# A change to a kernel

A Trainium2 kernel in Tile. Each change is traced through the code before it is run; then its result is given, and at the end why.

## The inputs

From the reference program:

~~~python
D_MODEL = 1024
BATCH = 1
SEQ = 256
DEPTH = 2
N_MIXERS = 2
POOL_WINDOWS = (2, 4, 8, 16)
N_POOL_GROUPS = len(POOL_WINDOWS)
POOL_GROUP_DIM = D_MODEL // N_POOL_GROUPS
HEAD_DIM = 64
N_HEADS = D_MODEL // HEAD_DIM
DIL_CONFIGS = ((128, 1), (512, 4), (2048, 16))
N_DIL_GROUPS = len(DIL_CONFIGS)
ATTN_WIDTH = N_HEADS * HEAD_DIM
QKV_WIDTH = N_DIL_GROUPS * 3 * ATTN_WIDTH
D_FF = 2816
MACARON_WEIGHT = 0.5
ALPHA = (2.0 * DEPTH) ** 0.25
BETA = (8.0 * DEPTH) ** -0.25
LN_EPS = 1e-5
MASK_VALUE = -1e30
kernel_name = "hybrid_pool_dilated_attn_macaron_deepnorm"
_drawn_inputs = setup_inputs
def setup_inputs(seed: int = 0) -> dict:
    key = jax.random.key(seed)
    ks = jax.random.split(key, 16)
    n_pool = (DEPTH + 1) // 2
    n_attn = DEPTH // 2
    f32 = jnp.float32
    def nrm(k, shape, scale):
        return jax.random.normal(k, shape, f32) * scale
    return {
        "x": jax.random.normal(ks[0], (BATCH, SEQ, D_MODEL), f32),
        "ffn1_w_gate": nrm(ks[1], (DEPTH, D_MODEL, D_FF), D_MODEL ** -0.5),
        "ffn1_w_up": nrm(ks[2], (DEPTH, D_MODEL, D_FF), D_MODEL ** -0.5),
        "ffn1_w_down": nrm(ks[3], (DEPTH, D_FF, D_MODEL), BETA * D_FF ** -0.5),
        "ffn2_w_gate": nrm(ks[4], (DEPTH, D_MODEL, D_FF), D_MODEL ** -0.5),
        "ffn2_w_up": nrm(ks[5], (DEPTH, D_MODEL, D_FF), D_MODEL ** -0.5),
        "ffn2_w_down": nrm(ks[6], (DEPTH, D_FF, D_MODEL), BETA * D_FF ** -0.5),
        "ln_gain": 1.0 + nrm(ks[7], (DEPTH, 3, D_MODEL), 0.02),
        "ln_bias": nrm(ks[8], (DEPTH, 3, D_MODEL), 0.02),
        "pool_w_in": nrm(ks[9], (n_pool, D_MODEL, D_MODEL), D_MODEL ** -0.5),
        "pool_w_group": nrm(ks[10], (n_pool, N_POOL_GROUPS, POOL_GROUP_DIM, POOL_GROUP_DIM),
                            POOL_GROUP_DIM ** -0.5),
        "pool_scale": 1.0 + nrm(ks[11], (n_pool, D_MODEL), 0.1),
        "pool_w_out": nrm(ks[12], (n_pool, D_MODEL, D_MODEL), BETA * D_MODEL ** -0.5),
        "attn_w_qkv": nrm(ks[13], (n_attn, D_MODEL, QKV_WIDTH), D_MODEL ** -0.5),
        "attn_w_out": nrm(ks[14], (n_attn, ATTN_WIDTH, D_MODEL), BETA * ATTN_WIDTH ** -0.5),
    }
def setup_inputs(seed=0):
    import zlib
    import numpy as np
    out = dict(_drawn_inputs(seed))
    spreads = {}
    factors = {}
    for name, (base, spread) in spreads.items():
        noise = np.random.default_rng([zlib.crc32(name.encode()), seed]).standard_normal(out[name].shape)
        drawn = base * np.exp(spread * noise) if base else spread * noise
        out[name] = jnp.asarray(drawn.astype(out[name].dtype))
    for name, factor in factors.items():
        out[name] = (out[name] * factor).astype(out[name].dtype)
    return out
~~~

## The kernel

This version passes the check below.

~~~python
import math
from contextlib import ExitStack, contextmanager
import numpy as np
import concourse.bass as bass
import concourse.tile as tile
from concourse import mybir
from concourse._compat import with_exitstack
F32 = mybir.dt.float32
F32R = mybir.dt.float32r
AF = mybir.ActivationFunctionType
ALU = mybir.AluOpType
AX = mybir.AxisListType
PSUM = bass.MemoryType.PSUM
P = 128
D = 1024
S = 256
DEPTH = 2
KT = D // P
D_FF = 2816
NFF = D_FF // P
N_HEADS = 16
HEAD_DIM = 64
N_GROUPS = 3
N_PAIRS = N_HEADS // 2
POOL_WINDOWS = (2, 4, 8, 16)
ALPHA = (2.0 * DEPTH) ** 0.25
LN_EPS = 1e-5
QSCALE = HEAD_DIM ** -0.5
FAR = 1e31
N_TOKEN_MAJOR = 3
N_HELD = 6
N_RAW = 3
AT_PROJ = (KT, KT + 1)
N_EARLY = 0
def _alibi(h):
    return 2.0 ** (-8.0 * (h + 1) / (N_GROUPS * N_HEADS))
@with_exitstack
def tile_trunk(ctx: ExitStack, tc: tile.TileContext, x, x_t, ffn_gu, ffn_d, ln_p, pool_in, pool_group,
               pool_scale, pool_out, attn_qk, attn_v, attn_out, ident_c, dist_c, qscale_c,
               window_c, out):
    nc = tc.nc
    const = ctx.enter_context(tc.tile_pool(name="const", bufs=1))
    wpool = ctx.enter_context(tc.tile_pool(name="wpool", bufs=4))
    xpool = ctx.enter_context(tc.tile_pool(name="xpool", bufs=1))
    lnpool = ctx.enter_context(tc.tile_pool(name="lnpool", bufs=2))
    small = ctx.enter_context(tc.tile_pool(name="small", bufs=4))
    psum = ctx.enter_context(tc.tile_pool(name="psum", bufs=2, space=PSUM))
    def bank(tag):
        return psum.tile([P, 512], F32, tag=tag, name=tag, bufs=4 if tag == "acc" else 2)
    def banks():
        return [bank("acc") for _ in range(2)]
    ident = const.tile([P, P], F32, name="ident")
    neg_half = const.tile([P, 1], F32, name="neg_half")
    nc.vector.memset(neg_half, -0.5)
    def split(hi, lo, src, scale=None):
        if scale is None:
            return (nc.scalar.copy(out=hi, in_=src),
                    nc.vector.tensor_tensor(out=lo, in0=src, in1=hi.bitcast(F32), op=ALU.subtract))
        return (nc.scalar.activation(out=hi, in_=src, func=AF.Copy, scale=scale),
                nc.vector.scalar_tensor_tensor(out=lo, in0=src, scalar=scale, in1=hi.bitcast(F32),
                                               op0=ALU.mult, op1=ALU.subtract))
    @contextmanager
    def behind(instructions):
        with ExitStack() as bctx:
            for ins in instructions or ():
                bctx.enter_context(tc.issue_after(ins.ins))
            yield
    def load_unit(src, pool=None, tag="w", n=2048, cuts=1):
        pool = pool or wpool
        both = pool.tile([P, 2, 2048], F32R, tag=tag, name=tag)
        hi, lo = both[:, 0], both[:, 1]
        half = n // 2
        for i in range(2):
            raw = wpool.tile([P, 1024], F32, tag="raw", name="raw", bufs=N_RAW)
            for j in range(cuts):
                r = slice(j * half // cuts, (j + 1) * half // cuts)
                s = slice(i * half + r.start, i * half + r.stop)
                nc.sync.dma_start(out=raw[:, r], in_=src[:, s])
                split(hi[:, s], lo[:, s], raw[:, r])
        return hi, lo
    def mm3(o, lhs, rhs, first, last):
        (lh, ll), (rh, rl) = lhs, rhs
        nc.tensor.matmul(o, lhsT=lh, rhs=rh, start=first, stop=False)
        nc.tensor.matmul(o, lhsT=lh, rhs=rl, start=False, stop=False)
        nc.tensor.matmul(o, lhsT=ll, rhs=rh, start=False, stop=last)
    def ln_params(i):
        gb = lnpool.tile([P, 2, D], F32, tag="gb", name="gb", bufs=1)
        nc.sync.dma_start(out=gb, in_=ln_p[i:i + 1].broadcast_to([P, 2, D]))
        return gb
    def new_xT():
        return (xpool.tile([P, KT, S], F32R, tag="xTh", name="xTh"),
                xpool.tile([P, KT, S], F32R, tag="xTl", name="xTl"))
    def transpose_x(y, xT, tt, b):
        ts = slice(tt * P, (tt + 1) * P)
        bs = slice(b * 4, (b + 1) * 4)
        tr = bank("tr").rearrange("p (k t) -> p k t", k=4)
        for k in range(4):
            c = b * 4 + k
            nc.tensor.transpose(tr[:, k, :], y[:, c * P:(c + 1) * P], ident)
        return split(xT[0][:, bs, ts], xT[1][:, bs, ts], tr)
    def layer_norm(acc, weight, before, gb):
        y = lnpool.tile([P, D], F32, tag="y", name="y", bufs=4)
        least = min(a.shape[1] for a in acc)
        stats = small.tile([P, 4, 6], F32, tag="stats", name="stats", bufs=2)
        pieces = []
        at = 0
        for a in acc:
            s = slice(at, at + a.shape[1])
            pieces.append(s)
            nc.vector.scalar_tensor_tensor(out=y[:, s], in0=before[:, s], scalar=ALPHA / weight, in1=a,
                                           op0=ALU.mult, op1=ALU.add)
            for c in range(s.start, s.stop, least):
                nc.vector.bn_stats(out=stats[:, c // least, :], in_=y[:, c:c + least])
            at = s.stop
        mv = small.tile([P, 2], F32, tag="mv", name="mv")
        nc.vector.bn_aggr(out=mv, in_=stats[:, :D // least])
        ve = small.tile([P, 1], F32, tag="ve", name="ve")
        nc.vector.tensor_scalar_add(ve, mv[:, 1:2], LN_EPS / weight ** 2)
        rstd = small.tile([P, 1], F32, tag="rstd", name="rstd")
        nc.gpsimd.tensor_tensor(out=rstd, in0=ve, in1=neg_half, op=ALU.pow)
        for s in pieces:
            nc.vector.scalar_tensor_tensor(out=y[:, s], in0=y[:, s], scalar=mv[:, 0:1], in1=gb[:, 0, s],
                                           op0=ALU.subtract, op1=ALU.mult)
        for s in pieces:
            nc.vector.scalar_tensor_tensor(out=y[:, s], in0=y[:, s], scalar=rstd, in1=gb[:, 1, s],
                                           op0=ALU.mult, op1=ALU.add)
        return y, pieces
    def finish(steps, weight, before, gb, at, prefetch, early):
        xT = new_xT()
        ahead = [load() for load in prefetch[:early]]
        run = steps(0)
        acc = next(run)
        for _ in run:
            pass
        ys = [layer_norm(acc, weight, before[0], gb)[0]]
        ahead += [load() for load in prefetch[early:]]
        run = steps(1)
        acc = next(run)
        for n, _ in enumerate(run):
            for b in range(2):
                if n == at[b]:
                    transpose_x(ys[0], xT, 0, b)
        ys.append(layer_norm(acc, weight, before[1], gb)[0])
        return xT, ys, [lambda b=b: transpose_x(ys[1], xT, 1, b) for b in range(2)], ahead
    def finish_last(steps, weight, before, gb):
        for tt in range(2):
            run = steps(tt)
            acc = next(run)
            for _ in run:
                pass
            y, pieces = layer_norm(acc, weight, before[tt], gb)
            for s in pieces:
                nc.sync.dma_start(out=out[tt * P:(tt + 1) * P, s], in_=y[:, s])
    def ffn_pools():
        fctx = ExitStack()
        return fctx, [fctx.enter_context(tc.tile_pool(name=n, bufs=b, reuse_waits="tile"))
                      for n, b in (("hpool", 2), ("dpool", 3))]
    def ffn_first(i, *pool):
        return [lambda f=f: load_unit(ffn_gu[i, f], *pool) for f in range(N_TOKEN_MAJOR)]
    def ffn(i, n_ln, xT, ys, second, pools, units=None, prefetch=None):
        first, last = units is None, prefetch is None
        fctx, (hpool, dpool) = pools
        with fctx:
            last_place = fctx.enter_context(tc.tile_pool(name="dlast", bufs=1, side="right", reuse_waits="tile"))
            xh, xl = xT
            hT = {}
            dw = {}
            ends = None
            n_major = 0 if first else N_TOKEN_MAJOR
            def gate(ps_g, ps_u, out):
                nc.scalar.activation(out=out, in_=ps_g, func=AF.Silu)
                nc.vector.tensor_tensor(out=out, in0=out, in1=ps_u, op=ALU.mult)
            def down_unit(f):
                if f % 2 == 1:
                    with behind(ends):
                        dw[f // 2] = load_unit(ffn_d[i, f // 2], last_place if f // 2 % 4 == 0 else dpool, "d")
            if n_major:
                hmh = hpool.tile([P, n_major, S], F32R, name="hmh", bufs=1)
                hml = hpool.tile([P, n_major, S], F32R, name="hml", bufs=1)
                for f in range(n_major):
                    hT[f] = (hmh[:, f], hml[:, f])
                hm = [hpool.tile([P, n_major * P], F32, tag="hm", name="hm") for _ in range(2)]
                def major(tt, f):
                    ts = slice(tt * P, (tt + 1) * P)
                    wh, wl = units[f]
                    ps = bank("mm")
                    for k in range(KT):
                        ks = slice(k * 256, (k + 1) * 256)
                        mm3(ps[:, :256], (xh[:, k, ts], xl[:, k, ts]), (wh[:, ks], wl[:, ks]),
                            k == 0, k == KT - 1)
                    gate(ps[:, :P], ps[:, P:2 * P], hm[tt][:, f * P:(f + 1) * P])
                def major_T(tt):
                    tr = bank("tr")[:, :n_major * P]
                    for f in range(n_major):
                        fs = slice(f * P, (f + 1) * P)
                        nc.tensor.transpose(tr[:, fs], hm[tt][:, fs], ident)
                    ts = slice(tt * P, (tt + 1) * P)
                    split(hmh[:, :, ts], hml[:, :, ts], tr.rearrange("p (f t) -> p f t", f=n_major))
                for f in range(n_major):
                    major(0, f)
                    if f == n_major - 2:
                        second[0]()
                        ends = second[1]()
                for f in range(n_major):
                    major(1, f)
                    if f == 0:
                        major_T(0)
            acc = [banks() for _ in range(2)]
            if last:
                acc[1] = [acc[1][0], acc[1][1][:, :256], bank("tr")[:, :256]]
            def down(f, tt, j):
                hh, hl = hT[f]
                wh, wl = dw[f // 2]
                ts = slice(tt * P, (tt + 1) * P)
                n = acc[tt][j].shape[1]
                at = (f % 2) * D + sum(a.shape[1] for a in acc[tt][:j])
                mm3(acc[tt][j], (hh[:, ts], hl[:, ts]), (wh[:, at:at + n], wl[:, at:at + n]), f == 0, f == NFF - 1)
            done = 0
            for f in range(NFF):
                if f >= n_major:
                    if first and f == 0:
                        wh, wl = load_first(xT)
                    else:
                        with behind(ends):
                            wh, wl = load_unit(ffn_gu[i, f], cuts=2 if first and f == 1 else 1)
                    whv = wh.rearrange("p (k m n) -> p k m n", k=KT, m=2)
                    wlv = wl.rearrange("p (k m n) -> p k m n", k=KT, m=2)
                    if first and f == 0:
                        parts = [bank("mm")[:, :S] for _ in range(2)]
                        order = [(m, k) for k in range(KT) for m in range(2)]
                    else:
                        ps = bank("mm")
                        parts = [ps[:, :S], ps[:, S:]]
                        order = [(m, k) for m in range(2) for k in range(KT)]
                    for m, k in order:
                        mm3(parts[m], (whv[:, k, m], wlv[:, k, m]), (xh[:, k], xl[:, k]), k == 0, k == KT - 1)
                        if n_major and f == n_major and (m, k) == (1, KT // 2 - 1):
                            major_T(1)
                    hT[f] = (hpool.tile([P, S], F32R, tag="hTh", name="hTh", bufs=N_HELD + 1),
                             hpool.tile([P, S], F32R, tag="hTl", name="hTl", bufs=N_HELD + 1))
                    h = hpool.tile([P, S], F32, tag="h", name="h")
                    gate(*parts, h)
                    split(hT[f][0], hT[f][1], h)
                down_unit(f)
                if f == 6:
                    gb = ln_params(n_ln)
                    if first:
                        load_x(ys)
                while n_major <= f and done < min(f, NFF - N_HELD):
                    for tt in range(2):
                        for j in range(len(acc[tt])):
                            down(done, tt, j)
                    done += 1
            def steps(tt):
                yield acc[tt]
                for j in range(len(acc[tt])):
                    for f in range(NFF - N_HELD, NFF):
                        down(f, tt, j)
                        yield
            if last:
                return finish_last(steps, 0.5, ys, gb)
            return finish(steps, 0.5, ys, gb, (N_HELD, N_HELD + 1), prefetch, len(prefetch))
    def project_out(units, lhs, i, ys, early, prefetch):
        w = [load_unit(units[u]) for u in range(4)]
        gb = ln_params(i)
        def steps(tt):
            ts = slice(tt * P, (tt + 1) * P)
            acc = banks()
            yield acc
            for ks in ([range(early), range(early, KT)] if tt == 0 else [range(KT)]):
                for j in range(2):
                    for k in ks:
                        wh, wl = w[k // 2]
                        lh, ll = lhs[k]
                        s = slice((k % 2) * D + j * 512, (k % 2) * D + (j + 1) * 512)
                        mm3(acc[j], (lh[:, ts], ll[:, ts]), (wh[:, s], wl[:, s]), k == 0, k == KT - 1)
                        yield
        return finish(steps, 1.0, ys, gb, AT_PROJ, prefetch, N_EARLY)
    def pool_mixer(xT, second, w):
        yctx = ExitStack()
        yp = yctx.enter_context(tc.tile_pool(name="yp", bufs=1, side="right", reuse_waits="tile"))
        yT = [(yp.tile([P, S], F32R, name=f"yTh{e}"), yp.tile([P, S], F32R, name=f"yTl{e}")) for e in range(KT)]
        with ExitStack() as pctx:
            pp = pctx.enter_context(tc.tile_pool(name="pp", bufs=1, reuse_waits="tile"))
            xh, xl = xT
            uh = pp.tile([P, 2, D], F32R, name="uh")
            ul = pp.tile([P, 2, D], F32R, name="ul")
            for tt in range(2):
                ts = slice(tt * P, (tt + 1) * P)
                acc = banks()
                for j in range(2):
                    for k in range(KT):
                        wh, wl = w[k // 2]
                        s = slice((k % 2) * D + j * 512, (k % 2) * D + (j + 1) * 512)
                        mm3(acc[j], (xh[:, k, ts], xl[:, k, ts]), (wh[:, s], wl[:, s]), k == 0, k == KT - 1)
                        if tt == 0 and j == 1 and k in (1, 2):
                            second[k - 1]()
                    s = slice(j * 512, (j + 1) * 512)
                    split(uh[:, tt, s], ul[:, tt, s], acc[j])
            scale = pp.tile([P, KT], F32, name="scale")
            nc.sync.dma_start(out=scale, in_=pool_scale)
            win = load_unit(window_c)
            gw = [t.rearrange("p (g c e) -> p g c e", g=4, c=2) for t in load_unit(pool_group)]
            def pooled(g):
                ps = bank("mm")
                for c in range(2):
                    cs = slice((2 * g + c) * P, (2 * g + c + 1) * P)
                    for tt in range(2):
                        ws = slice((4 * tt + g) * S, (4 * tt + g + 1) * S)
                        mm3(ps[:, c * S:(c + 1) * S], (uh[:, tt, cs], ul[:, tt, cs]),
                            (win[0][:, ws], win[1][:, ws]), tt == 0, tt == 1)
                mh = pp.tile([P, 2 * S], F32R, tag="mh", name="mh", bufs=2)
                ml = pp.tile([P, 2 * S], F32R, tag="ml", name="ml", bufs=2)
                split(mh, ml, ps)
                return mh, ml
            def grouped(g, m):
                ps = bank("tr")
                for e in range(2):
                    es = slice(e * P, (e + 1) * P)
                    for c in range(2):
                        cs = slice(c * S, (c + 1) * S)
                        mm3(ps[:, e * S:(e + 1) * S], (gw[0][:, g, c, es], gw[1][:, g, c, es]),
                            (m[0][:, cs], m[1][:, cs]), c == 0, c == 1)
                ks = [2 * g + e for e in range(2)]
                for e, k in enumerate(ks):
                    nc.scalar.activation(out=yT[k][0], in_=ps[:, e * S:(e + 1) * S], func=AF.Copy,
                                         scale=scale[:, k:k + 1])
                for e, k in enumerate(ks):
                    nc.vector.scalar_tensor_tensor(out=yT[k][1], in0=ps[:, e * S:(e + 1) * S],
                                                   scalar=scale[:, k:k + 1], in1=yT[k][0].bitcast(F32),
                                                   op0=ALU.mult, op1=ALU.subtract)
            before = None
            for g in range(4):
                now = pooled(g)
                if before is not None:
                    grouped(g - 1, before)
                before = now
            grouped(3, before)
        return yctx, yT
    def attn_v_units(p):
        return [load_unit(attn_v[p, n], n=1536) for n in range(2)]
    def attention(xT, second, ahead):
        octx = ExitStack()
        op = octx.enter_context(tc.tile_pool(name="op", bufs=1, side="right", reuse_waits="tile"))
        oT = [(op.tile([P, S], F32R, name=f"oTh{p}"), op.tile([P, S], F32R, name=f"oTl{p}")) for p in range(N_PAIRS)]
        with ExitStack() as actx:
            ap = actx.enter_context(tc.tile_pool(name="ap", bufs=2, reuse_waits="tile"))
            xh, xl = xT
            dist = ap.tile([P, 2, 512], F32, name="dist", bufs=1)
            nc.sync.dma_start(out=dist, in_=dist_c)
            qscale = ap.tile([P, N_PAIRS], F32, name="qscale", bufs=1)
            nc.sync.dma_start(out=qscale, in_=qscale_c)
            NKB = 4
            kbs = []
            for n in range(NKB):
                kb = (ap.tile([P, 2, S], F32R, name=f"kbh{n}", bufs=1),
                      ap.tile([P, 2, S], F32R, name=f"kbl{n}", bufs=1))
                for t in kb:
                    nc.gpsimd.memset(t[0:64, 1, :].bitcast(F32), 0.0)
                    nc.gpsimd.memset(t[64:128, 0, :].bitcast(F32), 0.0)
                kbs.append(kb)
            v12s = []
            for n in range(2):
                t = ap.tile([P, 2, 2, 2, P], F32, name=f"v12_{n}", bufs=1)
                nc.gpsimd.memset(t[:, :, :, :, 64:128], 0.0)
                v12s.append(t)
            v0s = {}
            def values(p, wv, tt):
                v12 = v12s[p % 2]
                ts = slice(tt * P, (tt + 1) * P)
                ps = bank("mm")
                for k in range(KT):
                    wh, wl = wv[k // 4]
                    ks = slice((k % 4) * 384, (k % 4 + 1) * 384)
                    mm3(ps[:, :384], (xh[:, k, ts], xl[:, k, ts]), (wh[:, ks], wl[:, ks]), k == 0, k == KT - 1)
                v = ap.tile([P, 2, 2, 64], F32R, tag="v0", name="v0", bufs=4)
                split(v[:, :, 0, :], v[:, :, 1, :], ps[:, :P].rearrange("p (h e) -> p h e", h=2))
                v0s[p, tt] = v
                for g in range(2):
                    nc.scalar.copy(out=v12[:, tt, g, :, 0:64],
                                   in_=ps[:, P + g * P:P + (g + 1) * P].rearrange("p (h e) -> p h e", h=2))
            values(0, ahead[0], 0)
            values(1, ahead[1], 0)
            second[0]()
            second[1]()
            values(0, ahead[0], 1)
            values(1, ahead[1], 1)
            for p in range(N_PAIRS):
                if p > 1:
                    wv = attn_v_units(p)
                    for tt in range(2):
                        values(p, wv, tt)
                v0 = [v0s[p, tt] for tt in range(2)]
                v12 = v12s[p % 2]
                qs, ks_ = [], []
                for g in range(N_GROUPS):
                    wh, wl = load_unit(attn_qk[p, g])
                    whv = wh.rearrange("p (k m n) -> p k m n", k=KT, m=2)
                    wlv = wl.rearrange("p (k m n) -> p k m n", k=KT, m=2)
                    ps = [bank("mm"), bank("acc")]
                    for m in range(2):
                        for k in range(KT):
                            mm3(ps[m][:, :S], (whv[:, k, m], wlv[:, k, m]),
                                (xh[:, k], xl[:, k]), k == 0, k == KT - 1)
                        if m == 0:
                            q = (ap.tile([P, S], F32R, tag="qh", name="qh", bufs=4),
                                 ap.tile([P, S], F32R, tag="ql", name="ql", bufs=4))
                            split(q[0], q[1], ps[0][:, :S], scale=qscale[:, p:p + 1])
                    kb = kbs[(p * N_GROUPS + g) % NKB]
                    rows = [slice(h * 64, (h + 1) * 64) for h in range(2)]
                    for h, r in enumerate(rows):
                        nc.scalar.copy(out=kb[0][r, h, :], in_=ps[1][r, :S])
                    for h, r in enumerate(rows):
                        nc.vector.tensor_tensor(out=kb[1][r, h, :], in0=ps[1][r, :S],
                                                in1=kb[0][r, h, :].bitcast(F32), op=ALU.subtract)
                    qs.append(q)
                    ks_.append(kb)
                ph = [(ap.tile([P, 2, S], F32R, tag="ph", name="ph", bufs=3),
                       ap.tile([P, 2, S], F32R, tag="pl", name="pl", bufs=3),
                       ap.tile([P, 2, 2, P], F32, tag="p12", name="p12", bufs=3)) for _ in range(2)]
                for tt in range(2):
                    ts = slice(tt * P, (tt + 1) * P)
                    sc = banks()
                    sb = sc[1].rearrange("p (h g k) -> p h g k", h=2, g=2)
                    mm3(sc[0], (qs[0][0][:, ts], qs[0][1][:, ts]),
                        tuple(t.rearrange("p h k -> p (h k)") for t in ks_[0]), True, True)
                    for g in (1, 2):
                        mm3(sb[:, :, g - 1, :], (qs[g][0][:, ts], qs[g][1][:, ts]),
                            tuple(t[:, :, ts] for t in ks_[g]), True, True)
                    for h in range(2):
                        s = ap.tile([P, 512], F32, tag="s", name="s", bufs=4)
                        nm = FAR * 1e3
                        for b in range(2):
                            least = small.tile([P, 1], F32, tag="nm", name="nm", bufs=8)
                            bs = slice(b * 256, (b + 1) * 256)
                            nc.vector.tensor_tensor_reduce(
                                out=s[:, bs], in0=dist[:, tt, bs], in1=sc[b][:, h * 256:(h + 1) * 256],
                                scale=_alibi(2 * p + h), scalar=nm, op0=ALU.add, op1=ALU.min, accum_out=least)
                            nm = least
                        total = small.tile([P, 1], F32, tag="total", name="total")
                        nc.scalar.activation(out=s, in_=s, func=AF.Exp, bias=nm, scale=-1.0, accum_out=total)
                        inv = small.tile([P, 1], F32, tag="inv", name="inv")
                        nc.vector.reciprocal(out=inv, in_=total)
                        nc.vector.tensor_scalar_mul(s, s, inv)
                        tr = bank("tr").rearrange("p (n q) -> p n q", n=4)
                        for n in range(4):
                            nc.tensor.transpose(tr[:, n, :], s[:, n * P:(n + 1) * P], ident)
                        split(ph[h][0][:, :, ts], ph[h][1][:, :, ts], tr[:, 0:2, :])
                        nc.scalar.copy(out=ph[h][2][:, tt], in_=tr[:, 2:4, :])
                of = ap.tile([P, S], F32, tag="of", name="of")
                o = bank("tr").rearrange("p (h q) -> p h q", h=2)
                for h in range(2):
                    n = 0
                    for kt in range(2):
                        for part in range(2):
                            nc.tensor.matmul(o[:, h, :], lhsT=v0[kt][:, h].rearrange("p a e -> p (a e)"),
                                             rhs=ph[h][part][:, kt, :], start=n == 0, stop=False)
                            n += 1
                    for tt in range(2):
                        for g in range(2):
                            nc.tensor.matmul(o[:, h, tt * P:(tt + 1) * P], lhsT=v12[:, tt, g, h, :],
                                             rhs=ph[h][2][:, tt, g, :], start=False, stop=(tt, g) == (1, 1))
                rest = ap.tile([64, 2, S], F32, tag="rest", name="rest")
                nc.scalar.copy(out=rest, in_=o[64:128])
                for h in range(2):
                    nc.vector.tensor_tensor(out=of[h * 64:(h + 1) * 64, :], in0=o[0:64, h, :], in1=rest[:, h, :], op=ALU.add)
                split(oT[p][0], oT[p][1], of)
        return octx, oT
    def load_first(xT):
        both = wpool.tile([P, 2, 2048], F32R, tag="w", name="w")
        hi, lo = both[:, 0], both[:, 1]
        raw_x = [lnpool.tile([P, D], F32, tag="y", name="y", bufs=4) for _ in range(2)]
        raw_w = [wpool.tile([P, 1024], F32, tag="raw", name="raw", bufs=N_RAW) for _ in range(2)]
        at = 0
        for ks in (1, 1, 2, 2, 2):
            n = ks * 256
            r = slice(at % 1024, at % 1024 + n)
            s = slice(at, at + n)
            k = at // 256
            rx, rw = raw_x[at // 1024][:, r], raw_w[at // 1024][:, r]
            nc.sync.dma_start(out=rx, in_=x_t[:, s])
            nc.sync.dma_start(out=rw, in_=ffn_gu[0, 0][:, s])
            split(xT[0][:, k:k + ks], xT[1][:, k:k + ks], rx.rearrange("p (k t) -> p k t", k=ks))
            split(hi[:, s], lo[:, s], rw)
            at += n
        return hi, lo
    def load_x(ys):
        for tt in range(2):
            nc.sync.dma_start(out=ys[tt], in_=x[tt * P:(tt + 1) * P, :])
        nc.sync.dma_start(out=ident, in_=ident_c)
    nc.scalar.activation(out=neg_half, in_=neg_half, func=AF.Silu)
    nc.vector.memset(neg_half, -0.5)
    xT = new_xT()
    ys = [lnpool.tile([P, D], F32, tag="y", name="y", bufs=4) for _ in range(2)]
    xT, ys, second, ahead = ffn(0, 0, xT, ys, None, ffn_pools(),
                                prefetch=[lambda u=u: load_unit(pool_in[u]) for u in range(4)])
    held, lhs = pool_mixer(xT, second, ahead)
    pools = ffn_pools()
    xT, ys, second, ahead = project_out(pool_out, lhs, 1, ys, 6, ffn_first(1, pools[1][1], "d"))
    held.close()
    xT, ys, second, ahead = ffn(1, 2, xT, ys, second, pools, ahead, ffn_first(2))
    xT, ys, second, ahead = ffn(2, 3, xT, ys, second, ffn_pools(), ahead,
                                [lambda p=p: attn_v_units(p) for p in range(2)])
    held, lhs = attention(xT, second, ahead)
    pools = ffn_pools()
    xT, ys, second, ahead = project_out(attn_out, lhs, 4, ys, 7, ffn_first(3, pools[1][1], "d"))
    held.close()
    ffn(3, 5, xT, ys, second, pools, ahead)
def _order():
    return np.arange(S).reshape(16, 4, 4).transpose(2, 1, 0).reshape(-1)
def _constants():
    t = _order()
    ident = np.eye(P, dtype=np.float32)
    gap = np.abs(t[:, None] - t[None, :]).astype(np.float64)
    near = np.where(gap <= 64, gap, FAR)
    qscale = np.empty((P, N_PAIRS), np.float32)
    for h in range(N_HEADS):
        qscale[(h % 2) * 64:(h % 2 + 1) * 64, h // 2] = -QSCALE / _alibi(h)
    dist = np.empty((P, 2, 512), np.float32)
    for tt in range(2):
        r = slice(tt * P, (tt + 1) * P)
        dist[:, tt, :256] = near[r]
        for g, d in ((1, 4), (2, 16)):
            same = (t[r, None] - t[None, r]) % d == 0
            step = 2.0 ** (-8.0 * g / N_GROUPS)
            dist[:, tt, 128 + g * 128:256 + g * 128] = np.where(same, gap[r, r] * step, FAR)
    window = np.zeros((4, S, S), np.float32)
    for g, w in enumerate(POOL_WINDOWS):
        lo, hi = np.clip(t - w // 2, 0, S), np.clip(t + w // 2, 0, S)
        inside = (t[:, None] >= lo[None, :]) & (t[:, None] < hi[None, :])
        window[g] = inside / (hi - lo).astype(np.float64) - np.eye(S)
    window = window.reshape(4, 2, P, S).transpose(2, 1, 0, 3).reshape(P, 2048)
    return ident, dist, qscale, np.ascontiguousarray(window)
def _rows_in_pairs(w):
    lead, (k, n) = w.shape[:-2], w.shape[-2:]
    w = w.reshape(*lead, k // 256, 2, P, n)
    return np.ascontiguousarray(np.swapaxes(w, -3, -2)).reshape(*lead, k // 256, P, 2 * n)
def _layout(a):
    order = _order()
    x = np.ascontiguousarray(np.asarray(a["x"]).reshape(S, D)[order])
    gu, dn = [], []
    for i in range(DEPTH):
        for n in ("ffn1", "ffn2"):
            two = np.stack([a[f"{n}_w_gate"][i], a[f"{n}_w_up"][i]])
            two = two.reshape(2, KT, P, NFF, P).transpose(3, 2, 1, 0, 4)
            gu.append(two.reshape(NFF, P, KT * 2 * P))
            dn.append(_rows_in_pairs(a[f"{n}_w_down"][i]))
    ln = np.stack([a["ln_gain"].reshape(DEPTH * 3, D), a["ln_bias"].reshape(DEPTH * 3, D)], axis=1)
    group = a["pool_w_group"][0].reshape(4, 2, P, 256).transpose(2, 0, 1, 3).reshape(P, 2048)
    scale = a["pool_scale"][0].reshape(KT, P).T
    qkv = a["attn_w_qkv"][0].reshape(KT, P, N_GROUPS, 3, N_PAIRS, P)
    qk = qkv[:, :, :, :2].transpose(4, 2, 1, 0, 3, 5).reshape(N_PAIRS, N_GROUPS, P, KT * 2 * P)
    v = qkv[:, :, :, 2].reshape(2, 4, P, N_GROUPS, N_PAIRS, P).transpose(4, 0, 2, 1, 3, 5)
    v = v.reshape(N_PAIRS, 2, P, 4 * N_GROUPS * P)
    x_t = x.T.reshape(KT, P, S).transpose(1, 0, 2).reshape(P, KT * S)
    arrays = [x, x_t, np.stack(gu), np.stack(dn), ln, _rows_in_pairs(a["pool_w_in"][0]), group, scale,
              _rows_in_pairs(a["pool_w_out"][0]), qk, v, _rows_in_pairs(a["attn_w_out"][0]), *_constants()]
    return [np.ascontiguousarray(t) for t in arrays]
_NAMES = ["x", "x_t", "ffn_gu", "ffn_d", "ln_p", "pool_in", "pool_group", "pool_scale", "pool_out",
          "attn_qk", "attn_v", "attn_out", "ident", "dist", "qscale", "window"]
def kernel(**inputs):
    import concourse.bacc as _bacc
    from concourse.bass_utils import run_bass_kernel_spmd as _run
    nc = _bacc.Bacc("TRN2", target_bir_lowering=False, num_devices=1)
    arrays, args = {}, []
    for name, a in zip(_NAMES, _layout({k: np.asarray(v) for k, v in inputs.items()})):
        arrays[f"in_{name}_dram"] = a
        args.append(nc.dram_tensor(f"in_{name}_dram", a.shape, mybir.dt.from_np(a.dtype), kind="ExternalInput").ap())
    args.append(nc.dram_tensor("out_dram", (S, D), F32, kind="ExternalOutput").ap())
    with tile.TileContext(nc) as tc:
        tile_trunk(tc, *args)
    got = _run(nc, [arrays], core_ids=[0]).results[0]["out_dram"]
    result = np.empty((1, S, D), got.dtype)
    result[0, _order()] = got
    return result
~~~

## The check

Each version is built for the chip and then run in the instruction-level simulator with its race detector on. The run must end, and the outputs must be finite and agree with the reference within bounds. A version can fail by a data race, a semaphore race, a deadlock, NaN or inf, wrong values, a read of memory that it has not written, or a refusal by the build. The simulator fills memory that was never written with NaN and refuses most reads of bytes that still belong to an earlier tile. Tile gives a tile its slot at its first write; tiles of one tag take their slots in the order in which the code first writes them, while other ready work may be reordered; a deadlock over slots is found when the kernel is built. The race detector takes semaphore waits and drains, with what follows from them, as order. Queue order serves between TensorE's matmuls and transposes, except in the row-tile case below; on another engine it does not order a compute instruction's write after an earlier compute instruction's read, whatever the distance. It also counts as data races, when nothing orders them, two engines on one PSUM bank and 32-partition quadrant, reads included; two matmuls from different row tiles of one tiling mode into one bank and quadrant; and two Pool instructions in which different Q7 cores both read or both write the same 16 partitions, the cores being counted from each operand's start partition. A wait on an engine's compute instruction covers its earlier compute instructions. Most reads of SBUF or PSUM bytes last written under another tensor's name are refused, padding included.

## Change 1, to the kernel above

~~~diff
--- before.py
+++ after.py
@@ -265,7 +265,7 @@
         gb = ln_params(i)
         def steps(tt):
             ts = slice(tt * P, (tt + 1) * P)
-            acc = banks()
+            acc = [bank("mm") for _ in range(2)] if tt == 0 and early == 7 else banks()
             yield acc
             for ks in ([range(early), range(early, KT)] if tt == 0 else [range(KT)]):
                 for j in range(2):
@@ -350,7 +350,7 @@
             nc.sync.dma_start(out=dist, in_=dist_c)
             qscale = ap.tile([P, N_PAIRS], F32, name="qscale", bufs=1)
             nc.sync.dma_start(out=qscale, in_=qscale_c)
-            NKB = 4
+            NKB = 3
             kbs = []
             for n in range(NKB):
                 kb = (ap.tile([P, 2, S], F32R, name=f"kbh{n}", bufs=1),
@@ -393,6 +393,7 @@
                 v0 = [v0s[p, tt] for tt in range(2)]
                 v12 = v12s[p % 2]
                 qs, ks_ = [], []
+                rows = [slice(h * 64, (h + 1) * 64) for h in range(2)]
                 for g in range(N_GROUPS):
                     wh, wl = load_unit(attn_qk[p, g])
                     whv = wh.rearrange("p (k m n) -> p k m n", k=KT, m=2)
@@ -403,16 +404,31 @@
                             mm3(ps[m][:, :S], (whv[:, k, m], wlv[:, k, m]),
                                 (xh[:, k], xl[:, k]), k == 0, k == KT - 1)
                         if m == 0:
-                            q = (ap.tile([P, S], F32R, tag="qh", name="qh", bufs=4),
-                                 ap.tile([P, S], F32R, tag="ql", name="ql", bufs=4))
-                            split(q[0], q[1], ps[0][:, :S], scale=qscale[:, p:p + 1])
-                    kb = kbs[(p * N_GROUPS + g) % NKB]
-                    rows = [slice(h * 64, (h + 1) * 64) for h in range(2)]
+                            ql = ap.tile([P, S], F32R, tag="ql", name="ql", bufs=4)
+                            if g == 0:
+                                qh = ap.tile([P, 2, S], F32R, tag="qh0", name="qh0", bufs=2)
+                                for h, r in enumerate(rows):
+                                    nc.scalar.activation(out=qh[r, h], in_=ps[0][r, :S], func=AF.Copy,
+                                                         scale=qscale[r, p:p + 1])
+                                for h, r in enumerate(rows):
+                                    nc.vector.scalar_tensor_tensor(
+                                        out=ql[r], in0=ps[0][r, :S], scalar=qscale[r, p:p + 1],
+                                        in1=qh[r, h].bitcast(F32), op0=ALU.mult, op1=ALU.subtract)
+                                for h, r in enumerate(rows):
+                                    nc.scalar.copy(out=qh[rows[1 - h], h], in_=qh[r, h].bitcast(F32))
+                            else:
+                                qh = ap.tile([P, S], F32R, tag="qh", name="qh", bufs=3)
+                                split(qh, ql, ps[0][:, :S], scale=qscale[:, p:p + 1])
+                    if g == 0:
+                        kb = (ap.tile([P, 2, S], F32R, tag="k0", name="k0", bufs=2),) * 2
+                    else:
+                        kb = kbs[(p * 2 + g - 1) % NKB]
                     for h, r in enumerate(rows):
                         nc.scalar.copy(out=kb[0][r, h, :], in_=ps[1][r, :S])
                     for h, r in enumerate(rows):
-                        nc.vector.tensor_tensor(out=kb[1][r, h, :], in0=ps[1][r, :S],
+                        nc.vector.tensor_tensor(out=kb[1][rows[1 - h] if g == 0 else r, h, :], in0=ps[1][r, :S],
                                                 in1=kb[0][r, h, :].bitcast(F32), op=ALU.subtract)
+                    q = (qh, ql)
                     qs.append(q)
                     ks_.append(kb)
                 ph = [(ap.tile([P, 2, S], F32R, tag="ph", name="ph", bufs=3),
@@ -422,8 +438,11 @@
                     ts = slice(tt * P, (tt + 1) * P)
                     sc = banks()
                     sb = sc[1].rearrange("p (h g k) -> p h g k", h=2, g=2)
-                    mm3(sc[0], (qs[0][0][:, ts], qs[0][1][:, ts]),
-                        tuple(t.rearrange("p h k -> p (h k)") for t in ks_[0]), True, True)
+                    k0 = ks_[0][0]
+                    for h, r in enumerate(rows):
+                        o = sc[0][:, h * 256:(h + 1) * 256]
+                        nc.tensor.matmul(o, lhsT=qs[0][0][:, h, ts], rhs=k0[:, h], start=True, stop=False)
+                        nc.tensor.matmul(o, lhsT=qs[0][1][r, ts], rhs=k0[r, h], start=False, stop=True)
                     for g in (1, 2):
                         mm3(sb[:, :, g - 1, :], (qs[g][0][:, ts], qs[g][1][:, ts]),
                             tuple(t[:, :, ts] for t in ks_[g]), True, True)
@@ -460,7 +479,7 @@
                         for g in range(2):
                             nc.tensor.matmul(o[:, h, tt * P:(tt + 1) * P], lhsT=v12[:, tt, g, h, :],
                                              rhs=ph[h][2][:, tt, g, :], start=False, stop=(tt, g) == (1, 1))
-                rest = ap.tile([64, 2, S], F32, tag="rest", name="rest")
+                rest = ap.tile([64, 2, S], F32, tag="rest", name="rest", bufs=1)
                 nc.scalar.copy(out=rest, in_=o[64:128])
                 for h in range(2):
                     nc.vector.tensor_tensor(out=of[h * 64:(h + 1) * 64, :], in0=o[0:64, h, :], in1=rest[:, h, :], op=ALU.add)
~~~

### Trace

1. The hunks, in order.
- `project_out.steps`: for `tt == 0 and early == 7` (the attention projection) the accumulators come from tag "mm" (2 slots) instead of "acc" (4 slots).
- `NKB` goes from 4 to 3: three zero-padded `kbh/kbl` pairs.
- `rows` moves above the `g` loop.
- For `g == 0`: new tag "qh0" `[P,2,S]`, written by two activations and two cross-half ScalarE copies; `ql` written per half; new tag "k0" `[P,2,S]` holds hi and lo of K. For `g` 1 and 2: "qh" has bufs 3, and the `kbs` index becomes `(p*2+g-1) % NKB`.
- Group 0 scores: `mm3` into `sc[0]` is replaced by two matmuls per head, one with K=128 and one with K=64 on `rows[h]`.
- "rest" gets bufs 1.

2. Tag "mm" in `project_out`. Can the two slots deadlock? The last "mm" tile in `attention` is `ps[0]` of p=7, g=2, released once `split(qh, ql, ...)` has read it. `steps(0)` takes both slots, and `layer_norm` reads them. The next "mm" user is `major(0, 0)` in `ffn(3, ...)`, later in the code. `N_EARLY = 0`, and the prefetch is `load_unit` only, with no PSUM. `steps(1)` still uses "acc". Each `acc[j]` is its own bank with `start` at `k == 0`; ranges 0..6 then 7 keep one group per bank. No cycle forms.

3. `kbs` indices. p=0 uses 0 and 1; p=1 uses 2 and 0; p=2 uses 1 and 2; p=7 uses 14%3=2 and 15%3=0. The two indices within a pair always differ. The rewrite of index 0 at p=1 follows the p=0 score matmuls in trace order, so Tile records the write-after-read. The zero halves are never overwritten, since for `g != 0` the output rows are `r`.

4. Coverage of "qh0". For h=0, `qh[0:64, 0]` is written by the activation, then `qh[64:128, 0]` by `nc.scalar.copy(out=qh[rows[1 - h], h], in_=qh[r, h]...)`. For h=1, `qh[64:128, 1]` and then `qh[0:64, 1]`. All four quarters are written before `lhsT=qs[0][0][:, h, ts]`. The copy reads what the same engine has just written, a tracked read-after-write on the tile. `ql[0:64]` and `ql[64:128]` are both written. In the `scalar_tensor_tensor`, `in0` is the only PSUM tensor, and `scalar` and `in1` both start at `r.start`, so the SBUF start partitions agree. The ScalarE copy moves 64 partitions between start 0 and start 64; `nc.scalar.copy(out=rest, in_=o[64:128])` is the same shift, from PSUM. The Trainium skill does not say more on such a shift.

5. Coverage of "k0". `kb[0]` and `kb[1]` are one tile. For h=0, hi lands in `[0:64, 0]` and lo in `[64:128, 0]`; for h=1, hi in `[64:128, 1]` and lo in `[0:64, 1]`. Every byte is written, so no memset is needed. The `tensor_tensor` has one PSUM input and one SBUF input, both at `r`, with the output in the other half; `of[h*64:(h+1)*64]` from `o[0:64]` is an existing shift of that kind. Output and input do not overlap.

6. Arithmetic. For h=0 the first matmul contracts 128 rows: `[qh; qh]` against `[kh; kl]` gives qh·kh + qh·kl. The second, `ql[0:64]` against `k0[0:64, 0]`, adds ql·kh. For h=1 the first gives qh·kl + qh·kh and the second uses rows 64:128. These are the three products of `mm3`. Columns `h*256:(h+1)*256` match the later `in1=sc[b][:, h*256:(h+1)*256]`.

7. Written-bits in `sc[0]`. The Trainium skill, "PSUM — Partial Sum Buffer", states that a first matmul clears the bits of the whole bank on the quadrants written, and leaves the data. The order is A0 (start, columns 0:256), B0 (add), A1 (start, columns 256:512), B1 (add). A1 clears head 0's bits after B0, and nothing adds to columns 0:256 afterwards. Values survive as long as the four take effect in this order.

8. Slots. "ql": three live per pair, bufs 4. "qh": two live, bufs 3. "qh0" and "k0": one live, bufs 2. "rest": the next copy waits for two DVE adds that depend on nothing later. "acc": `ps[1]` and `sc` use is unchanged. All counts suffice.

9. Space in pool `ap`, per partition. One `kb` pair fewer: -4096 B. "qh" 4 to 3 slots: -1024 B. "qh0": +2×2048 = +4096 B. "k0": +4096 B. "rest" 2 to 1: -2048 B. Net +1024 B. The growth is small, and the absolute total depends on pool placement that is not printed.

10. Neighbours of the new matmuls on TensorE, all writing the one bank `sc[0]` on partitions 0:128, since `ts` gives M=128.
- A0: rows 0:128, full array.
- B0: `lhsT=qs[0][1][0:64, ts]`, `rhs=k0[0:64, 0]`, K=64, row position 0.
- A1: rows 0:128.
- B1: `lhsT=qs[0][1][64:128, ts]`, `rhs=k0[64:128, 1]`, K=64, row position 64.
The Trainium skill, "TensorE: Matmul & The Clock Gate", ties the row position of a tile to the start partition of the operands, so B0 and B1 are different row tiles of the same 64-row mode. Until now every matmul and transpose contracted over 128 rows; the zero padding of `kbs` made that so.

11. Is B1 ordered after B0? They write disjoint columns but the same bank and all four quadrants. The Trainium skill's PSUM page states that different row tiles cannot access one bank at the same time and that software must synchronise them; disjoint columns do not help. Tile gives two TensorE instructions queue order only, and the check does not accept queue order across row tiles. A semaphore path is therefore needed. B1 waits on `ql` and `k0`, produced by DVE in the `g == 0` trip, before any score matmul. A1 waits on `qh0` and `k0`, likewise independent of B0. No reader of `sc[0]` stands between B0 and B1 in the trace: the `tensor_tensor_reduce` lines come after the whole `for h, r in enumerate(rows)` loop and the `g` 1 and 2 matmuls. A1 lies between them in the queue, but it is a matmul, not a wait or a drain. Nothing printed orders the pair.

12. First occurrence: p=0, tt=0, in the first `sc = banks()` of `attention`. It recurs at tt=1 and up to p=7, sixteen times in all.

13. Weighing. Slots, coverage, arithmetic and written-bits close. A refusal remains possible, from the 1 KiB growth or the K=64 float32r operands, but no printed line shows it. The pair B0 and B1 is present on every schedule; the one doubt is whether the full-array A1 between them is counted as separating the row tiles, which the stated rule does not grant. The forecast is a data race on the `sc[0]` bank between matmuls of row tiles 0 and 64.

Verdict before the run: it fails with a data race (chance of passing: 30 in 100).

### Result

The version failed with a data race.

~~~text
PsumBankConflict: PSUM bank conflict (core 0): PE WRITE(acc_6699) and the earlier PE WRITE(acc_6699) both use PSUM bank 1, partitions 0-31, and nothing orders them: the earlier instruction is PE instruction #4566 and engine PE is only synchronized with PE instructions through #4468. PSUM collision: two Tensor Engine matmuls from different row tiles (stationary operands at SBUF partitions 0 and 64, tiling mode 64x128) write the same PSUM bank quadrant (partitions 0-127 and 0-127) without ordering. The PE array runs different row tiles of one tiling mode concurrently; on trn2 this is NRT error 1004 (PSUM_COLLISION) at 4 or more fp32 columns per matmul and silently wrong sums at 1-2 columns.
Prior Instruction I-6702 :  PE Matmult out=[dt.float32@acc_6699_set:[[512, 128], [1, 256]]] in=[dt.float32r@k0_6554_set:[[512, 64], [1, 256]], dt.float32r@ql_6522_set:[[256, 64], [1, 128]]] start_tensor_calc=False stop_tensor_calc=True tile_size=(64, 128) tile_position=(0, 0) 
Current Instruction I-6704 :  PE Matmult out=[dt.float32@acc_6699_set+256:[[512, 128], [1, 256]]] in=[dt.float32r@k0_6554_set+33024:[[512, 64], [1, 256]], dt.float32r@ql_6522_set+16384:[[256, 64], [1, 128]]] start_tensor_calc=False stop_tensor_calc=True tile_size=(64, 128) tile_position=(64, 0)  update:S[PE_49]+=4
~~~

## Trying a fix

Trace steps 10 and 11 found it: I-6702 is B0 at tile position (0, 0), I-6704 is B1 at (64, 0), both writing acc_6699, with PE synchronized only through #4468. Head 1 needs its own bank; an idle "mm" slot leaves "acc" demand unchanged.

~~~diff
--- before.py
+++ after.py
@@ -440,6 +440,7 @@
                     sb = sc[1].rearrange("p (h g k) -> p h g k", h=2, g=2)
                     k0 = ks_[0][0]
+                    near = [t[:, :256] for t in (sc[0], bank("mm"))]
                     for h, r in enumerate(rows):
-                        o = sc[0][:, h * 256:(h + 1) * 256]
+                        o = near[h]
                         nc.tensor.matmul(o, lhsT=qs[0][0][:, h, ts], rhs=k0[:, h], start=True, stop=False)
                         nc.tensor.matmul(o, lhsT=qs[0][1][r, ts], rhs=k0[r, h], start=False, stop=True)
@@ -454,5 +455,6 @@
                             bs = slice(b * 256, (b + 1) * 256)
                             nc.vector.tensor_tensor_reduce(
-                                out=s[:, bs], in0=dist[:, tt, bs], in1=sc[b][:, h * 256:(h + 1) * 256],
+                                out=s[:, bs], in0=dist[:, tt, bs],
+                                in1=near[h] if b == 0 else sc[1][:, h * 256:(h + 1) * 256],
                                 scale=_alibi(2 * p + h), scalar=nm, op0=ALU.add, op1=ALU.min, accum_out=least)
                             nm = least
~~~

Row tiles 0 and 64 now write different banks, and a reused bank first waits for the reductions that read it. "mm" takes one extra tile per `tt` against two slots; each is released by a reduction that needs nothing later, so no slot cycle is expected. PSUM and SBUF totals stay as built. A later fault that the early stop hid, in the copied halves or in the attention projection, is the main remaining risk. Chance of passing: 87 in 100.

The patched version passed the check.

The pass confirms that separate banks per head remove the collision: the K=64 matmuls and their row positions stay, so the patch cures the fault and keeps the change. It was not run on a chip. Given up is the single bank for both heads: group 0 scores of head 1 now hold an "mm" slot, which the later `ps[0]` tiles, `values` calls and `steps(0)` of the attention projection share. A bank of its own for head 1 is one remedy, not the only one: a semaphore wait that orders the two K=64 matmuls would also meet the rule. The printed code shows no other K=64 pair to mend.

## Why change 1 failed

The rule is the one in the message and on the page cited in step 11: matmuls from different row tiles of one mode may not write one bank and quadrant at once, and software must order those that would. The zero halves of `kbs` kept score matmuls at 128 rows before the change. The page gives error 1004 from 4 columns up, and these write 256; whether the pair overlaps on a chip across the matmul between them was not tried.

The trace in hindsight. One detail of step 11 is false: the rows of `k0` that the K=64 matmuls read, `k0[r, h]`, are the hi half, written by ScalarE in `nc.scalar.copy(out=kb[0][r, h, :], in_=ps[1][r, :S])`, not by DVE. The conclusion stands, since that write also comes before the score matmuls and does not depend on the first K=64 matmul.

Steps 10 and 11 decided the case, and both conclusions hold. The result settles the doubt of step 13: the full-array matmul between the two is not counted as order. It also removes the two possible refusals, since the failing version built and ran with the +1024 B and with K=64 float32r operands. Step 12's first occurrence, p=0 and tt=0, is likely; the message does not name the trip.

In the patched version the last "mm" tile of `attention` is head 1's score bank, no longer the `ps[0]` of step 2. Its pass showed no second fault behind the first.

To carry over. When a change slices `lhsT` and `rhs` so that two matmuls run on different row tiles of one tiling mode, as here with 64 partitions starting at 0 and at 64, check whether both write the same PSUM bank and quadrant. If they do, order them with a semaphore path or an explicit drain, give each row tile its own bank, or keep both matmuls on one row tile, as the zero halves of `kbs` did. Disjoint columns do not help, and the check counts neither queue order nor a full-array matmul between them as order across row tiles.
